# A change to a kernel

A Trainium2 kernel in raw Bass. Each change is traced through the code before it is run; then its result is given, and at the end why.

## The inputs

From the reference program:

~~~python
D_MODEL = 1024
BATCH = 1
SEQ = 512
DEPTH = 2
DEEPNORM_ALPHA = (2 * DEPTH) ** 0.25
DEEPNORM_BETA = (8 * DEPTH) ** -0.25
LN_EPS = 1e-5
ROPE_THETA = 500000.0
ROPE_FRACTION = 4
RWKV_HEAD_DIM = 64
RWKV_DIM = D_MODEL // 2
RWKV_HEADS = RWKV_DIM // RWKV_HEAD_DIM
DECAY_LORA = max(32, int(round(1.8 * D_MODEL ** 0.5 / 32)) * 32)
ICLR_LORA = max(32, int(round(1.8 * D_MODEL ** 0.5 / 32)) * 32)
GATE_LORA = max(32, int(round(0.6 * D_MODEL ** 0.8 / 32)) * 32)
RWKV_GN_EPS = 64e-5
RWKV_PROJ_COLS = 3 * RWKV_DIM + DECAY_LORA + ICLR_LORA + GATE_LORA
MOBA_HEAD_DIM = 128
MOBA_WIDTH = D_MODEL - RWKV_DIM
MOBA_HEADS = MOBA_WIDTH // MOBA_HEAD_DIM
MOBA_BLOCK = 256
MOBA_TOPK = 3
MOBA_Q_CHUNK = 16
AB_IN_COLS = RWKV_PROJ_COLS + 3 * MOBA_WIDTH
AB_OUT_COLS = RWKV_DIM + MOBA_WIDTH
DIL_PAIRS = ((128, 1), (512, 4), (2048, 16))
DIL_GROUPS = len(DIL_PAIRS)
DIL_HEAD_DIM = 128
DIL_HEADS = D_MODEL // DIL_HEAD_DIM
C_WIDTH = DIL_HEADS * DIL_HEAD_DIM
def setup_inputs(seed=0):
    out = dict(first_inputs(seed))
    for name, value in second_inputs(seed + 1).items():
        if name != "x":
            out[name + "_2"] = value
    return out
def setup_inputs(seed=0):
    import zlib
    import numpy as np
    out = dict(_drawn_inputs(seed))
    spreads = {}
    factors = {'ab_w_up': 8.0,
     'ab_a0': 6.435,
     'ab_k_k': 156.455,
     'ab_k_a': 8.0,
     'ab_lnx_g': 8.0,
     'ab_lnx_b': 8.0,
     's5_lambda_re_2': 200.0,
     'mix_gain_2': 3.59,
     'ln_mix_post_2': 3.131,
     'ln_ffn_pre_2': 3.376,
     'ln_ffn_post_2': 48.163,
     's5_lambda_im_2': 24.221,
     's5_b_re_2': 33.704,
     's5_b_im_2': 34.184,
     's5_c_re_2': 34.68,
     's5_c_im_2': 33.864,
     's5_log_dt_2': 24.345}
    for name, (base, spread) in spreads.items():
        noise = np.random.default_rng([zlib.crc32(name.encode()), seed]).standard_normal(out[name].shape)
        drawn = base * np.exp(spread * noise) if base else spread * noise
        out[name] = jnp.asarray(drawn.astype(out[name].dtype))
    for name, factor in factors.items():
        out[name] = (out[name] * factor).astype(out[name].dtype)
    return out
~~~

## The kernel

This version passes the check below. Parts that the changes do not touch are left out, as marked.

~~~python
from collections import namedtuple
from contextlib import ExitStack
import numpy as np
import concourse.bass as bass
from concourse import mybir
F32 = mybir.dt.float32
F32R = mybir.dt.float32r
BF16 = mybir.dt.bfloat16
ALU = mybir.AluOpType
ACT = mybir.ActivationFunctionType
AX = mybir.AxisListType
P = 128
# ... lines 13 to 20 left out
C = 64
NCH = T // C
# ... lines 23 to 35 left out
    at, out = 0, {}
# ... lines 37 to 77 left out
    both = lambda m: np.concatenate([m, m], 0)
# ... lines 79 to 98 left out
class Core:
    def __init__(self, nc, io, ctx):
# ... lines 101 to 113 left out
        at, size = at_of("W"), KT * P * 4
# ... lines 115 to 119 left out
        self.banks = ctx.enter_context(nc.psum_tensor("banks", [P, 8, T], F32))
        self.psum = [self.banks[:, i, :] for i in range(8)]
# ... lines 122 to 161 left out
    def __init__(self, core, name, at=None, end=None):
        core.stage += 1
        self.core, self.nc, self.tag = core, core.nc, f"{name}{core.stage}_"
        self.ctx = ExitStack()
        self.own, self.cleared = [], []
        self.at, self.end = at_of("S") if at is None else at, end_of("W") if end is None else end
# ... lines 168 to 178 left out
        at, self.at = self.at, self.at + (n + 31) // 32 * 32
        assert self.at <= self.end, (self.tag, name, self.at - self.end)
        return self.nc.alloc_sbuf_tensor_at(self.tag + name, shape, dt, offset=at)
    def placed(self, name, shape, at, dt=F32):
# ... lines 183 to 189 left out
        self.cleared, self.core.to_clear = self.core.to_clear, []
# ... lines 191 to 207 left out
def inv_root(act, out, src, sem, bias=0.0, scale=1.0):
    done(act, act.activation(out, src, ACT.Ln, bias=bias, scale=scale), sem)
# ... lines 210 to 220 left out
class Plain(Evac):
    def __init__(self, Z, off=0):
        self.Z, self.off = Z, off
    def act(self, act, core, b, i):
        act.activation(self.Z[:, b + self.off, :], core.bank(i), ACT.Copy).then_inc(core.freed(i), 1)
# ... lines 226 to 247 left out
    def __init__(self, hh, hl, n, before=None):
        self.hh, self.hl, self.before = hh, hl, before
# ... lines 250 to 272 left out
class Gated(Evac):
    pair = 2
    def __init__(self, hh, hl, rms, before=None):
        self.hh, self.hl, self.rms, self.before = hh, hl, rms, before
# ... lines 277 to 281 left out
    def act(self, act, core, b, i):
# ... lines 283 to 289 left out
        act.activation(self.hh[:, m, :], self.prod[:], ACT.Copy).then_inc(self.s.hidden_hi, 1)
# ... lines 291 to 311 left out
class Shift(Evac):
    def __init__(self, Z, at, order, params_in, tiles):
        self.Z, self.at, self.order, self.params_in, self.tiles = Z, at, order, params_in, tiles
# ... lines 315 to 319 left out
    def act(self, act, core, b, i):
# ... lines 321 to 324 left out
        act.activation(self.tmp[b % 2][:, 1:T + 1], core.bank(i), ACT.Copy).then_inc(core.freed(i), 1)
# ... lines 326 to 340 left out
class MobaTiles(Evac):
    def __init__(self, Z, at):
        self.Z, self.at = Z, at
# ... lines 344 to 346 left out
    def act(self, act, core, b, i):
        h, r = divmod(b, 3)
        act.activation(self.Z[:, 15 + 4 * r + h, :], core.bank(i), ACT.Copy, scale=1.0 if r else P ** -0.5).then_inc(core.freed(i), 1)
# ... lines 350 to 366 left out
class Moba:
    FROM = 3
    def __init__(self, core, st, Z, O, tiles, cast):
        self.core, self.Z, self.O, self.tiles, self.cast = core, Z, O, tiles, cast
# ... lines 371 to 379 left out
        core, s = self.core, self.s
# ... lines 381 to 390 left out
        core, s = self.core, self.s
# ... lines 392 to 399 left out
    def turn(self, pe, i, h, qb):
        core, s = self.core, self.s
# ... lines 402 to 408 left out
        core, s = self.core, self.s
# ... lines 410 to 417 left out
    def pe(self, pe, j):
        if self.item(j - 1):
            self.turn(pe, *self.item(j - 1))
# ... lines 421 to 428 left out
    def act(self, act, j):
        core, s = self.core, self.s
        if self.item(j - 2) and self.item(j - 2)[2] == NT - 1:
            i, h, qb = self.item(j - 2)
            act.wait_ge(s.mixed, i + 1)
            act.activation(self.O[:, 4 + h, :], core.psum[6], ACT.Copy).then_inc(s.mixed_out, 1)
        if self.item(j - 1):
# ... lines 436 to 440 left out
            act.activation(self.probt[:, 0:n], core.psum[4][:, 0:n], ACT.Copy).then_inc(s.turned_out, 1)
        if self.item(j):
            i, h, qb = self.item(j)
            if qb == 0:
# ... lines 445 to 447 left out
                act.activation(self.vtok[h % 2], core.psum[5].rearrange("p (b k) -> p b k", k=P), ACT.Copy).then_inc(s.vtok_out, 1)
# ... lines 449 to 454 left out
        core, s = self.core, self.s
# ... lines 456 to 464 left out
class RwkvInputs:
    def __init__(self, core, st, Z, small, norm, gate, AR, elast, shift, moba):
        self.core, self.Z, self.shift, self.moba, self.norm = core, Z, shift, moba, norm[:]
# ... lines 468 to 483 left out
        core, s = self.core, self.s
# ... lines 485 to 522 left out
    def act(self, act, j):
        core, s, Z = self.core, self.s, self.Z
# ... lines 525 to 552 left out
        if j == 26:
# ... lines 554 to 558 left out
            for c in range(4):
                act.wait_ge(s.gate_in, c + 1)
                act.activation(self.gate[:, c, :], core.bank(self.moba.b0 + 23 + c), ACT.Copy).then_inc(s.gate_out, 1)
    def dve(self, dve, j):
        core, s, k, a, kk = self.core, self.s, self.k, self.a, self.kk
# ... lines 564 to 584 left out
        if j == 23:
            dve.wait_ge(s.kk_sum, 4)
            dve.tensor_scalar(self.norm, core.banks[:, 3:7, :], 1e-24, None, ALU.max).then_inc(s.clamped, 1)
# ... lines 588 to 618 left out
        self.core = core
# ... lines 620 to 633 left out
        core = self.core
# ... lines 635 to 637 left out
        core = self.core
# ... lines 639 to 648 left out
class LayerNorm:
    shifts = True
    def __init__(self, core, st, tag, gain, bias, parts, rms=False, spill=None):
        self.core, self.gain, self.bias, self.spill = core, gain, bias, spill
# ... lines 653 to 664 left out
    def mean_of(self, k, cols):
# ... lines 666 to 669 left out
        return self.core.banks[:, SHIFT_BANK:MEAN_BANK + 1, HALVES[0]]
# ... lines 671 to 673 left out
        core = self.core
# ... lines 675 to 682 left out
        core = self.core
# ... lines 684 to 687 left out
        core = self.core
# ... lines 689 to 711 left out
        core, s, Y = self.core, self.s, self.core.Y
# ... lines 713 to 726 left out
        core, s = self.core, self.s
# ... lines 728 to 735 left out
        core, s, Y, line = self.core, self.s, self.core.Y, self.core.line
# ... lines 737 to 746 left out
        core, s, line = self.core, self.s, self.core.line
# ... lines 748 to 795 left out
        core, s, Y, line = self.core, self.s, self.core.Y, self.core.line
# ... lines 797 to 859 left out
class RmsPost:
    shifts = False
    def __init__(self, core, st, tag, post, parts=None, pre=None, restored=None):
        self.core, self.post, self.pre, self.restored = core, post, pre, restored
# ... lines 864 to 875 left out
        core = self.core
# ... lines 877 to 893 left out
        core, s = self.core, self.s
# ... lines 895 to 901 left out
        core, s, line = self.core, self.s, self.core.line
# ... lines 903 to 907 left out
    def act_last(self, act, evac, whole):
        core, s, line = self.core, self.s, self.core.line
        def square(h):
            i, cols = self.b0 + KD - 1 + h, HALVES[h]
            if isinstance(evac, Plain):
                act.activation(core.Y[:, KD - 1, cols], core.bank(i)[:, cols], ACT.Copy).then_inc(core.freed(i), 1)
# ... lines 914 to 919 left out
        def high(i):
            k, cols = self.items[i]
            act.wait_ge(s.x, i + 1)
            act.activation(self.xh[:, k, cols], core.X[:, k, cols], ACT.Copy, scale=core.param(self.pre, k)).then_inc(self.src_hi, 1)
# ... lines 924 to 942 left out
        core, s, X, Y, line = self.core, self.s, self.core.X, self.core.Y, self.core.line
# ... lines 944 to 1003 left out
class Split:
    items = None
    late = None
    def __init__(self, st, src, parts, landed=None):
        self.src, self.landed = src, landed
# ... lines 1009 to 1011 left out
    def high(self, act, k):
        if self.landed:
            act.wait_ge(self.landed[k], 16)
        act.activation(self.xh[:, k, :], self.src[:, k, :], ACT.Copy).then_inc(self.src_hi, 1)
# ... lines 1016 to 1024 left out
class Begun:
# ... lines 1026 to 1028 left out
        self.src, self.begun, self.rest, self.last = src, begun, rest, last
# ... lines 1030 to 1032 left out
    def high(self, act, k):
        act.activation(self.xh[:, k, :], self.src[:, k, :], ACT.Copy).then_inc(self.src_hi, 1)
# ... lines 1035 to 1041 left out
        self.src_lo, self.before = lo, before
# ... lines 1043 to 1047 left out
    def __init__(self, core, st, tag, n_blocks, kts, segments, source, norm=None, beside=(), ring=GEMM_BANKS, ahead=()):
        self.core, self.source, self.norm, self.beside = core, source, norm, beside
# ... lines 1050 to 1070 left out
class Chain:
    def __init__(self, core, st, parts, aside=None, aside_at=8, split_before=False, split_on=False, begun=None, onward=None, entered=False):
        self.core, self.parts, self.aside, self.aside_at = core, parts, aside, aside_at
# ... lines 1074 to 1077 left out
        self.paces = {}
    def slot(self, u):
        return self.core.w_hi[u % SLOTS], self.core.w_lo[u % SLOTS]
    def load(self, sp, u):
        core = self.core
# ... lines 1083 to 1085 left out
        ups = self.paces.get(u)
# ... lines 1087 to 1089 left out
        for i, (sem, upto) in enumerate(ups):
            rows = slice(i * P // PIECES, (i + 1) * P // PIECES)
# ... lines 1092 to 1094 left out
        core, upto = self.core, min(self.splits + RAW, len(self.core.stream))
        for u in range(core.n_loaded, upto):
            self.load(sp, u)
        core.n_loaded = upto
    def high(self, act, u):
        core = self.core
        n = core.stream[u][1] * P
        more = sum(PIECES - 1 for p in core.in_pieces if p % RAW == u % RAW and p <= u)
        act.wait_ge(core.w_landed[u % RAW], 16 * (u // RAW + 1 + more))
        act.activation(core.w_hi[u % SLOTS][:, 0:n], core.raw[u % RAW][:, 0:n], ACT.Copy).then_inc(core.hi_ready, 1)
    def low(self, dve, u):
        core = self.core
# ... lines 1107 to 1110 left out
    def act(self, act):
        core, first = self.core, self.parts[0].source
# ... lines 1113 to 1120 left out
        for part in self.parts:
# ... lines 1122 to 1124 left out
            for j in range(part.n):
                u = part.u0 + j
                if part.norm and j == part.n - 1:
# ... lines 1128 to 1130 left out
                    continue
# ... lines 1132 to 1150 left out
    def dve(self, dve):
        core, first = self.core, self.parts[0].source
# ... lines 1153 to 1164 left out
        for part in self.parts:
# ... lines 1166 to 1169 left out
            for j in range(part.n):
                u = part.u0 + j
                if part.norm and j == part.n - 1:
# ... lines 1173 to 1177 left out
                    continue
# ... lines 1179 to 1207 left out
    def pe(self, pe):
        core = self.core
        if self.begun:
            self.begun.pe(pe)
        for part in self.parts:
# ... lines 1213 to 1217 left out
            for j in range(part.n_outer, part.n):
                u = part.u0 + j
                b, i = divmod(j, part.U)
                if self.entered and u == self.u0:
                    continue
# ... lines 1223 to 1226 left out
                if part.norm and b == KD - 1:
                    self.in_halves(pe, part, j, before)
                    continue
# ... lines 1230 to 1253 left out
        core, (xh, xl) = self.core, self.onward
        u, bank = core.n_units, GEMM_BANKS[core.ring_at]
# ... lines 1256 to 1265 left out
    def in_halves(self, pe, part, j, before):
        core, src, u, i = self.core, part.source, part.u0 + j, j % part.U
        banks = core.bank(part.b0 + KD - 1), core.bank(part.b0 + KD)
        hi, lo = self.slot(u)
        def products(h, k):
            w, kk, cols = slice(k * P, (k + 1) * P), before + k, HALVES[h]
            bank, last = banks[h][:, cols], i == part.U - 1 and k == part.kts[i] - 1
# ... lines 1273 to 1290 left out
    def by_items(self, pe, part):
        core, src = self.core, part.source
        units = range(part.n_outer)
        banks = [core.bank(part.b0 + i) for i in units]
        for n, (k, cols) in enumerate(src.items):
            w, last = slice(k * P, (k + 1) * P), n == len(src.items) - 1
            for i in units:
# ... lines 1298 to 1303 left out
                pe.matmul(banks[i][:, cols], hi[:, w], src.xh[:, k, cols], start=n == 0, stop=False, skip_group_check=True)
                pe.matmul(banks[i][:, cols], lo[:, w], src.xh[:, k, cols], start=False, stop=False, skip_group_check=True)
# ... lines 1306 to 1308 left out
            for i in units:
                hi, lo = self.slot(part.u0 + i)
                mm = pe.matmul(banks[i][:, cols], hi[:, w], src.xl[:, k, cols], start=False, stop=last, skip_group_check=True)
# ... lines 1312 to 1314 left out
        core, part = self.core, self.parts[0]
        src, bank, w = part.source, core.bank(part.b0 + i), slice(k * P, (k + 1) * P)
# ... lines 1317 to 1319 left out
            pe.wait_ge(core.split_ready, part.u0 + i + 1)
            self.bank_for(pe, part.b0 + i)
        pe.wait_ge(src.src_hi, n + 1)
        pe.matmul(bank, hi[:, w], src.xh[:, k, :], start=n == 0, stop=False)
        pe.matmul(bank, lo[:, w], src.xh[:, k, :], start=False, stop=False)
        pe.wait_ge(src.src_lo, n + 1)
        pe.matmul(bank, hi[:, w], src.xl[:, k, :], start=False, stop=False)
    def rest(self, pe, part):
        core, src = self.core, part.source
        units = range(part.n_outer)
        banks = [core.bank(part.b0 + i) for i in units]
        for k in src.rest:
            n, w = src.order.index(k), slice(k * P, (k + 1) * P)
            pe.wait_ge(src.src_hi, n + 1)
            for i in units:
                hi, lo = self.slot(part.u0 + i)
                pe.matmul(banks[i], hi[:, w], src.xh[:, k, :], start=False, stop=False)
                pe.matmul(banks[i], lo[:, w], src.xh[:, k, :], start=False, stop=False)
            pe.wait_ge(src.src_lo, n + 1)
            for i in units:
                hi, lo = self.slot(part.u0 + i)
                mm = pe.matmul(banks[i], hi[:, w], src.xl[:, k, :], start=False, stop=n == KD - 1)
                if n == KD - 1:
                    mm.then_inc(core.unit_used, 1)
    def outer(self, pe, part):
        if self.begun and part is self.parts[0]:
            self.rest(pe, part)
            return
        core, src = self.core, part.source
        units = range(part.n_outer)
        banks = [core.bank(part.b0 + i) for i in units]
        if part.u0 and isinstance(src, Split):
            keep_busy(core, pe, SHIFT_BANK, 3)
        for k in range(KD):
            w = slice(k * P, (k + 1) * P)
            for i in units:
                hi, lo = self.slot(part.u0 + i)
                if k == 0:
                    pe.wait_ge(core.split_ready, part.u0 + i + 1)
                    self.bank_for(pe, part.b0 + i)
                if i == 0:
                    pe.wait_ge(src.src_hi, k + 1)
                pe.matmul(banks[i], hi[:, w], src.xh[:, k, :], start=k == 0, stop=False)
                pe.matmul(banks[i], lo[:, w], src.xh[:, k, :], start=False, stop=False)
            for side, steps in part.ahead:
                if k < len(steps):
                    side.middle(pe, steps[k][0])
            pe.wait_ge(src.src_lo, k + 1)
            for i in units:
                hi, lo = self.slot(part.u0 + i)
                mm = pe.matmul(banks[i], hi[:, w], src.xl[:, k, :], start=False, stop=k == KD - 1)
                if k == KD - 1:
                    mm.then_inc(core.unit_used, 1)
            for side, steps in part.ahead:
                if k < len(steps):
                    side.pe(pe, steps[k][0])
                    for j in steps[k][1:]:
                        side.middle(pe, j)
                        side.pe(pe, j)
    def run(self, st, pool=None, sync_first=None, sync=None, scalar_first=None, scalar_last=None):
        block = st.block(pool)
        @block.sync
        def _(sp):
            if sync_first:
                sync_first(sp)
            self.loads(sp)
            if sync:
                sync(sp)
        @block.scalar
        def _(act):
            if scalar_first:
                scalar_first(act)
            self.act(act)
            if scalar_last:
                scalar_last(act)
        @block.vector
        def _(dve):
            self.dve(dve)
        @block.tensor
        def _(pe):
# ... lines 1400 to 1406 stand in the diff
    timed = lambda c: half(c % 2)
    tokens = lambda ap: ap.rearrange("p c n t -> p (c n t)").rearrange("p (a n e t) -> p a n e t", a=2, n=NCH, e=2)
    tok_of = lambda ap, c, e, n: tokens(ap)[timed(c), c // 2, n, e]
    heads = [(2 * q + b, q, b, e) for q in range(2) for b in range(2) for e in range(2)]
    chunked = lambda ap: ap.rearrange("p c (n t) -> p c n t", t=C)
    grouped = lambda ap: ap.rearrange("p c t -> p (c t)").rearrange("p (a h e m t) -> p a h e m t", a=2, h=2, e=2, t=C)
    groups = [(a, h) for a in range(2) for h in range(2)]
    of_head = lambda ap, c, e, n: ap[timed(c), c // 2, n // 4, e, n % 4]
    of_chunk = lambda ap, n: ap[:, :, n // 4, :, n % 4, :]
    paired = lambda ap: ap.rearrange("p (q b) t -> p q b t", b=2)
    rows = lambda ap: ap.rearrange("p b m t -> p (b m t)")
    tokB, tokK = (st.placed(n, [P, 4, NCH, C], at_of("S") + (8 + 4 * i) * TILE) for i, n in enumerate(("tokB", "tokK")))
    tokA = st.placed("tokA", [P, 4, NCH, C], LINE_AT(0))
    tokV = chunked(Z[:, 8:12, :])
    Q = st.placed("Q", [P, 2, 2, 4, C], Z1_AT + 13 * TILE)
    states, SAs = Q[:, 0], Q[:, 1]
    squares = st.placed("squares", [P, T], Z1_AT + 12 * TILE)
    inverse, starts, centred = (st.placed(n, shape, at_of("Y") + i * TILE) for n, i, shape in
                                (("inverse", 4, [P, 2, T]), ("starts", 6, [P, 2, 4, C]), ("centred", 7, [P, P])))
    r, k, v = Z[:, 0:4, :], Z[:, 4:8, :], Z[:, 8:12, :]
    lw, a, kk = Z[:, 15:19, :], Z[:, 19:23, :], Z[:, 23:27, :]
    at, rt = AR[:, :, :, 0, :], AR[:, :, :, 1, :]
    bt, kt, bonus = chunked(a), chunked(k), O[:, 0:4, :]
    Nt, X, XT = grouped(kk), grouped(k), grouped(Y[:, 0:4, :])
    Arb, Aak, Ark = grouped(lw), grouped(a), grouped(r)
    s = st.sems("copied bonus_ready preset shifted gated gate_scaled const_ready "
                "tok tok_out pairs masked x_first "
                "q_ready q_out x_prod x_sum x_turned "
                "d_ready d_out xd_ready xd_out a_ready a_out sa_ready sa_out h_ready h_out start_ready states_in y_ready y_out "
                "squared var log inv y_scaled", "rwkv_")
    PAIR_BANKS, TOK_BANKS = (slice(0, 2), slice(2, 4)), (slice(4, 6), slice(6, 8))
    PAIR_BANK, TOK_BANK = ((0, 1), (2, 3)), ((4, 5), (6, 7))
    Q_BANK, X_BANK, D_BANKS, XD_BANKS = (6, 7), (2, 3), (4, 5, 4, 5), (0, 1, 4, 5)
    SA_BANKS, H_BANKS, Y_BANKS = slice(0, 2), slice(2, 4), slice(4, 6)
    H_BANK, Y_BANK, VAR_BANK = (2, 3), (4, 5), 6
    TOK = [("b", 0), ("k", 0), ("a", 0), ("b", 1), ("k", 1), ("a", 1), ("v", 0), ("v", 1)]
    TOK_IN = {"b": bt, "k": kt, "a": at, "v": chunked(v)}
    TOK_OUT = {"b": tokB, "k": tokK, "a": tokA, "v": tokV}
    tok_at = lambda what, a: TOK.index((what, a)) + 1
    SPANS = [(0, 1), (2, 3), (4, 5), (6,), (7,)]
    DONE = [2, 4, 6, 7, 8]
    def span_of(flat, i, n=None):
        if len(SPANS[i]) == 1:
            return flat[:, 256 * (i % 2):256 * (i % 2) + 256].rearrange("p (c t) -> p c t", t=C)
        both = flat.rearrange("p (c n t) -> p c n t", n=2, t=C)
        return both if n is None else both[:, :, n % 2]
    def chunks_of(ap, i):
        n = SPANS[i][0]
        return ap[:, :, n] if len(SPANS[i]) == 1 else ap[:, :, n:n + 2]
    two_banks = lambda banks: core.banks[:, banks, 0:2 * C].rearrange("p b (q t) -> p q b t", t=C)
    def lvl(name, i):
        m = core.const(name)[:, i * C:(i + 1) * C]
        return m.rearrange("p (o u t) -> p o u t", o=1, u=1).broadcast_to([P, 2, 4, C])
    in_group = lambda bank: core.psum[bank].rearrange("p (e m t) -> p e m t", e=2, t=C)
    of_bank = lambda e, m: slice((4 * e + m) * C, (4 * e + m + 1) * C)
# ... lines 1462 to 1469 stand in the diff
    level0 = core.const("lmask")[:, 0:C].bitcast(mybir.dt.uint32).rearrange("p (o u t) -> p o u t", o=1, u=1).broadcast_to([P, 2, 4, C])
    MASKED = [3, 6, 8, 10, 13, 16, 18, 20]
    def scalar(act):
        for c in range(2):
            act.activation(bonus[:, c, :], core.psum[3 + c], ACT.Copy).then_inc(s.copied, 1)
        for a_, h in groups:
            act.activation(XT[:, a_, h], lvl("lmask", 6), ACT.Copy).then_inc(s.preset, 1)
        for i, (what, c) in enumerate(TOK):
            act.wait_ge(s.tok, i + 1)
            if what == "v":
                act.wait_ge(s.bonus_ready, 2)
            act.activation(TOK_OUT[what][:, 2 * c:2 * c + 2], core.banks[:, TOK_BANKS[i % 2], :].rearrange("p b (n t) -> p b n t", t=C),
                           ACT.Copy).then_inc(s.tok_out, 1)
            if 2 <= i < 5:
                chain.high(act, u0 + i - 2)
        act.wait_ge(s.bonus_ready, 2)
        for c in range(4):
            act.activation(O[:, c, :], O[:, c, :], ACT.Identity, bias=core.param("gnb", c)).then_inc(s.shifted, 1)
            act.wait_ge(s.d_ready, c + 1)
            act.activation(Aak[:, groups[c][0], groups[c][1]], in_group(D_BANKS[c]), ACT.Copy).then_inc(s.d_out, 1)
        for c in range(4):
            act.wait_ge(s.xd_ready, c + 1)
            act.activation(Aak[:, groups[c][0], groups[c][1]], in_group(XD_BANKS[c]), ACT.Copy).then_inc(s.xd_out, 1)
        for k in source.begun:
            source.high(act, k)
        def answer(n):
            act.wait_ge(s.y_ready, n + 1)
            banks = H_BANKS if n == NCH - 1 else Y_BANKS
            act.activation(paired(at[:, :, n]), two_banks(banks), ACT.Copy).then_inc(s.y_out, 1)
        def square(n):
            i = min(n // 2, 3) + (n == 7)
            if i:
                act.wait_ge(s.var, i if i < 4 else 3)
            act.wait_ge(s.y_out, n + 1)
            act.activation(span_of(squares, i, n), at[:, :, n], ACT.Square).then_inc(s.squared, 1)
        def logs(i):
            inv = span_of(inverse[:, i % 2], i)
            act.wait_ge(s.var, i + 1)
            if i > 1:
                act.wait_ge(s.y_scaled, 3 * (i - 2) + 1)
            width = 4 * C * len(SPANS[i])
            src = core.psum[VAR_BANK][:, 0:width]
            src = src.rearrange("p (c t) -> p c t", t=C) if len(SPANS[i]) == 1 else src.rearrange("p (c n t) -> p c n t", n=2, t=C)
            act.activation(inv, src, ACT.Ln, bias=core.param("eps_gn"), scale=1.0 / 64).then_inc(s.log, 1)
            act.wait_ge(s.log, i + 1)
            act.activation(inv, inv, ACT.Exp, scale=-0.5).then_inc(s.inv, 1)
        for n in range(NCH):
            answer(n)
            if n in (2, 4, 6):
                logs(n // 2 - 1)
            square(n)
            for c in {2: (0,), 3: (1, 2, 3)}.get(n, ()):
                act.wait_ge(s.gated, c + 1)
                act.activation(gate[:, c, :], gate[:, c, :], ACT.Copy, scale=core.param("gng", c)).then_inc(s.gate_scaled, 1)
        logs(3)
        logs(4)
        act.wait_ge(s.y_scaled, 3 * len(SPANS))
    def vector(dve):
        dve.tensor_tensor(bonus[:, 2:4], core.banks[:, 5:7, :], v[:, 2:4], ALU.mult).then_inc(s.bonus_ready, 1)
        dve.scalar_tensor_tensor(centred[:], core.const("blk"), -1.0 / 64, ident, ALU.mult, ALU.add).then_inc(s.const_ready, 1)
        def products(p):
            return core.banks[:, PAIR_BANKS[p % 2], :].rearrange("p b (m u) -> p b m u", u=P)
        for a_ in range(2):
            for h in range(2):
                p, g = 4 * a_ + h, 2 * a_ + h
                pairs = products(p)
                dve.wait_ge(s.pairs, p + 1)
                dve.tensor_tensor(Nt[:, a_, h], pairs[:, :, :, 0:C], lvl("rmask", 0), ALU.mult).then_inc(s.masked, 1)
                dve.tensor_tensor(Arb[:, a_, h], pairs[:, :, :, C:P], lvl("rmask", 1), ALU.mult).then_inc(s.masked, 1)
                dve.wait_ge(s.preset, g + 1)
                dve.copy_predicated(XT[:, a_, h], level0, pairs[:, :, :, 0:C]).then_inc(s.masked, 1)
            if not a_:
                dve.wait_ge(s.copied, 2)
                dve.tensor_tensor(bonus[:, 0:2], bonus[:, 0:2], v[:, 0:2], ALU.mult).then_inc(s.bonus_ready, 1)
            dve.wait_ge(s.tok, tok_at("b", a_))
            for h in range(2):
                p = 4 * a_ + 2 + h
                pairs = products(p)
                dve.wait_ge(s.pairs, p + 1)
                dve.tensor_tensor(Aak[:, a_, h], pairs[:, :, :, 0:C], lvl("rmask", 2), ALU.mult).then_inc(s.masked, 1)
                dve.tensor_tensor(Ark[:, a_, h], pairs[:, :, :, C:P], lvl("rmask", 3), ALU.mult).then_inc(s.masked, 1)
            dve.wait_ge(s.tok, tok_at("k", a_))
            dve.wait_ge(s.masked, MASKED[4 * a_ + 1])
            for h in range(2):
                dve.transpose(rows(X[:, a_, h]), rows(XT[:, a_, h])).then_inc(s.x_first, 1)
        for n in range(1, 22):
            if n <= 20:
                l, c = divmod(n + 3, 4)
                dve.wait_ge(s.q_ready, n)
                if n > 2:
                    dve.wait_ge(s.x_prod, n - 2)
                dve.tensor_tensor(Q[:, c % 2], in_group(Q_BANK[c % 2]), lvl("lmaskt", l), ALU.mult).then_inc(s.q_out, 1)
            if n > 1:
                c = (n - 2) % 4
                view, g = in_group(X_BANK[c % 2]), groups[c]
                dve.wait_ge(s.x_prod, n - 1)
# ... lines 1566 to 1574 left out
        def question(n):
# ... lines 1576 to 1579 left out
            asked = core.banks[:, pair, 2 * C * i:2 * C * i + 2 * C].rearrange("p b (q t) -> p q b t", t=C)
            dve.tensor_tensor(paired(at[:, :, n]), asked, before, ALU.mult).then_inc(s.a_out, 1)
        def told(n):
            dve.wait_ge(s.sa_ready, n)
            dve.tensor_tensor(paired(SAs[:, n % 2]), two_banks(SA_BANKS), of_chunk(Aak, n), ALU.add).then_inc(s.sa_out, 1)
        def state(n):
            new = states[:, (n + 1) % 2]
            dve.wait_ge(s.h_ready, n + 1)
# ... lines 1588 to 1598 left out
        def finish(i, step):
            y, inv = chunks_of(at, i), span_of(inverse[:, i % 2], i)
            o, g = chunks_of(chunked(O[:, 0:4, :]), i), chunks_of(chunked(gate), i)
            if step == 0:
                dve.wait_ge(s.inv, i + 1)
                dve.tensor_tensor(y, y, inv, ALU.mult).then_inc(s.y_scaled, 1)
            if step == 1:
                dve.wait_ge(s.gate_scaled, 4)
                dve.wait_ge(s.y_scaled, 3 * i + 1)
                dve.tensor_tensor(y, y, g, ALU.mult).then_inc(s.y_scaled, 1)
            if step == 2:
                dve.wait_ge(s.y_scaled, 3 * i + 2)
                dve.tensor_tensor(o, o, y, ALU.add).then_inc(s.y_scaled, 1)
        question(1)
        question(2)
        state(0)
        start(1)
        question(3)
        question(4)
        told(1)
        gated(0)
        state(1)
        start(2)
        source.low(dve, 4)
        source.low(dve, 5)
        told(2)
        question(5)
        question(6)
        source.low(dve, 6)
        state(2)
        start(3)
        gated(1)
        told(3)
        question(7)
        gated(2)
        state(3)
        start(4)
        gated(3)
        told(4)
        source.low(dve, 7)
        finish(0, 0)
        state(4)
        start(5)
        told(5)
        state(5)
        start(6)
        finish(0, 1)
        told(6)
        finish(0, 2)
        finish(1, 0)
        state(6)
        start(7)
        told(7)
        for i, steps in ((1, (1, 2)), (2, (0, 1, 2)), (3, (0, 1, 2)), (4, (0, 1, 2))):
            for step in steps:
                finish(i, step)
    def tensor(pe):
        def pair(p, of, a_, h):
            banks = PAIR_BANK[p % 2]
            if p == 1:
                pe.wait_ge(s.copied, 1)
            if p > 1:
                pe.wait_ge(s.masked, MASKED[p - 2])
            for m in range(4):
                for b in range(2):
                    c, n = 2 * a_ + b, 4 * h + m
                    for e in range(2):
                        mm = pe.matmul(core.psum[banks[e]][timed(c), m * P:(m + 1) * P], of[half(e), c, n],
                                       AR[half(e), c, n].rearrange("p a t -> p (a t)"), start=True, stop=True)
            mm.then_inc(s.pairs, 1)
        def tok(i):
            what, a_ = TOK[i]
            banks, src = TOK_BANK[i % 2], TOK_IN[what]
            if i < 2:
                pe.wait_ge(s.copied, 2)
                pe.wait_ge(s.bonus_ready, 1)
            else:
                pe.wait_ge(s.tok_out, i - 1)
            if what == "v":
                pe.wait_ge(s.const_ready, 1)
# ... lines 1679 to 1686 stand in the diff
            pe.wait_ge(s.masked, MASKED[4 * a_ + 2 + h])
            pe.wait_ge(s.tok_out, tok_at("v", a_))
            if g > 1:
                pe.wait_ge(s.d_out, g - 1)
            for b, m, e in in_chunk:
                c, n = 2 * a_ + b, 4 * h + m
                mm = pe.matmul(core.psum[D_BANKS[g]][timed(c), of_bank(e, m)], of_head(Aak, c, e, n), tok_of(tokV, c, e, n), start=True, stop=True)
            mm.then_inc(s.d_ready, 1)
        pair(0, bt, 0, 0)
        pair(1, bt, 0, 1)
        tok(0)
        tok(1)
        pair(2, kt, 0, 0)
        pair(3, kt, 0, 1)
        tok(2)
        pair(4, bt, 1, 0)
        pair(5, bt, 1, 1)
        tok(3)
        tok(4)
        pair(6, kt, 1, 0)
        pair(7, kt, 1, 1)
        tok(5)
        tok(6)
        tok(7)
        for g in range(2):
            values_in(g)
        def level_products(n, g):
            last = n > 16
            a_, h = groups[g]
            pe.wait_ge(s.q_out, n)
            if n > 4:
                pe.wait_ge(s.x_turned, n - 4)
            if n > 2:
                pe.wait_ge(s.x_sum, n - 2)
            for b, m, e in in_chunk:
                rows_ = timed(b)
                q, xt = Q[rows_, g % 2, e, m], XT[rows_, a_, h, e, m]
                mm = pe.matmul(core.psum[X_BANK[g % 2]][rows_, of_bank(e, m)], q if last else xt, xt if last else q, start=True, stop=True)
            mm.then_inc(s.x_prod, 1)
        n = 0
        for l in range(1, 6):
            for g in range(4):
                n += 1
                a_, h = groups[g]
                pe.wait_ge(s.x_first, g + 1)
                if n < 3:
                    pe.wait_ge(s.tok_out, 8)
                if l > 1:
                    pe.wait_ge(s.x_sum, n - 4)
                if n > 2:
                    pe.wait_ge(s.q_out, n - 2)
                for b, m, e in in_chunk:
                    rows_ = timed(b)
                    mm = pe.matmul(core.psum[Q_BANK[g % 2]][rows_, of_bank(e, m)], Nt[rows_, a_, h, e, m], X[rows_, a_, h, e, m], start=True, stop=True)
                mm.then_inc(s.q_ready, 1)
                if n > 1:
                    if n < 4:
                        pe.wait_ge(s.masked, MASKED[-1])
                    level_products(n - 1, (g - 1) % 4)
                if n in (5, 7):
                    pe.wait_ge(s.masked, MASKED[-1])
                    values_in((n - 1) // 2)
        level_products(n, 3)
        for g, (a_, h) in enumerate(groups):
            pe.wait_ge(s.x_sum, 17 + g)
            pe.wait_ge(s.d_out, 4)
            for b, m, e in in_chunk:
                rows_ = timed(b)
                mm = pe.matmul(core.psum[XD_BANKS[g]][rows_, of_bank(e, m)], XT[rows_, a_, h, e, m], Aak[rows_, a_, h, e, m], start=True, stop=True)
            mm.then_inc(s.xd_ready, 1)
        def asked(ns, banks):
            for i, n in enumerate(ns):
                for c, q, b, e in heads:
                    mm = pe.matmul(core.psum[banks[b]][half(e), (2 * i + q) * C:(2 * i + q + 1) * C], tok_of(tokA, c, e, n), of_head(XT, c, e, n),
                                   start=True, stop=True)
            mm.then_inc(s.a_ready, 1)
        def told(n):
            pe.wait_ge(s.a_out, n)
            pe.wait_ge(s.h_out, n)
            for c, q, b, e in heads:
                mm = pe.matmul(core.psum[e][timed(c), q * C:(q + 1) * C], at[half(e), c, n], states[half(e), n % 2, c], start=True, stop=True)
            mm.then_inc(s.sa_ready, 1)
        answers = lambda n, c, e: SAs[timed(c), n % 2, c - c % 2 + e] if n else of_head(Aak, c, e, 0)
# ... lines 1770 to 1773 left out
        def state_answers(n):
# ... lines 1775 to 1778 left out
            mm.then_inc(s.h_ready, 1)
# ... lines 1780 to 1792 left out
        def y_answers(n):
            for c, q, b, e in heads:
                mm = pe.matmul(y_at(n, q, b, e), answers(n, c, e), of_head(Arb, c, e, n), start=False, stop=True, skip_group_check=True)
            mm.then_inc(s.y_ready, 1)
# ... lines 1797 to 1862 left out
        self.core, self.x = core, x
# ... lines 1864 to 1872 left out
        core, s, x, l = self.core, self.s, self.x, self.l
# ... lines 1874 to 1883 left out
        core, s, x, l, cum, parts, mid = self.core, self.s, self.x, self.l, self.cum, self.parts, self.mid
# ... lines 1885 to 1914 left out
class Forget:
    FROM = 8
    def __init__(self, core, st, q, k, v, gates, at):
        self.core, self.q, self.k, self.v, self.gates = core, q, k, v, gates
# ... lines 1919 to 1935 left out
        core, s = self.core, self.s
# ... lines 1937 to 1948 left out
    def turn(self, pe, i):
        core, s = self.core, self.s
# ... lines 1951 to 1960 left out
        core, s = self.core, self.s
# ... lines 1962 to 1971 left out
    def answer(self, pe, j):
# ... lines 1973 to 1975 left out
        if 1 <= i <= 16:
            self.turn(pe, i - 1)
# ... lines 1978 to 1985 left out
    def act(self, act, j):
        core, s = self.core, self.s
        i = self.item(j)
        if 0 <= i < 2:
            act.wait_ge(s.vturned, i + 1)
            act.activation(self.vtok[i][:], core.psum[7].rearrange("p (b k) -> p b k", k=P), ACT.Copy).then_inc(s.vtok_out, 1)
        if 1 <= i <= 16:
# ... lines 1993 to 1996 left out
            act.activation(self.probt[:, 0:(qb + 1) * P], core.psum[7][:, 0:(qb + 1) * P], ACT.Copy).then_inc(s.turned_out, 1)
# ... lines 1998 to 2006 left out
        if 1 <= i <= 16:
# ... lines 2008 to 2010 left out
            act.activation(self.v[rows, h // 2, qb * P:(qb + 1) * P], core.psum[7][rows, 0:P], ACT.Copy).then_inc(s.mixed_out, 1)
# ... lines 2012 to 2014 left out
        core, s = self.core, self.s
# ... lines 2016 to 2031 left out
        at = at_of("H") + 2 * PIECE[1] * TILE
# ... lines 2033 to 2035 left out
class Prepare:
    LOGS, SUMS, CONV = 19, 20, 21
    def __init__(self, core, st, Z, scan, to):
        self.core, self.Z, self.scan, self.to = core, Z, scan, to
        self.s = st.sems("log logsig b conv delta", "late_")
    def act(self, act, j):
        core, s, tmp, f = self.core, self.s, self.to.first, self.Z[:, 2:4, :]
# ... lines 2043 to 2050 left out
    def dve(self, dve, j):
        core, s, tmp, b, f = self.core, self.s, self.to.first, self.to.b, self.Z[:, 2:4, :]
# ... lines 2053 to 2059 left out
        if 0 <= c < 3:
            conv, z = self.to.conv[:, c, :], self.Z[:, 10 + c, :]
# ... lines 2062 to 2068 left out
    def pool(self, gp):
        s, b = self.s, self.to.b
        gp.wait_ge(s.b, 2)
        for i, (m, to) in enumerate(((1, self.to.first), (2, self.to.second))):
            if i:
                gp.wait_ge(self.scan.s.x_used, 6)
            d, bb = Hgrn.blocks(to[:], m), Hgrn.blocks(b[:], m)
# ... lines 2076 to 2098 left out
class Mlstm:
    PAIRED = (0, 2, 1, 3)
    def __init__(self, core, st, Z, source, low, conv, at):
        self.core, self.Z, self.conv = core, Z, conv
# ... lines 2103 to 2111 left out
        self.s = st.sems("rows_out rows_in lows_in ones conv sig silu vt tok_out scores diag weight weight_done heads_sum low_out den_out inv h_out", "ml_")
# ... lines 2113 to 2125 left out
    def turn(self, pe):
        core, s, ml = self.core, self.s, slice(32, 36)
# ... lines 2128 to 2135 left out
    def score(self, pe, i):
        core, s = self.core, self.s
# ... lines 2138 to 2140 left out
        if i == 0:
            pe.wait_ge(s.silu, 2)
            pe.wait_ge(s.tok_out, 5)
# ... lines 2144 to 2150 left out
        core, s = self.core, self.s
# ... lines 2152 to 2160 left out
    def values(self, act):
        core, s = self.core, self.s
        for h in range(4):
            c, rows = h // 2, HALF_ROWS[h % 2]
            act.wait_ge(s.vt, c + 1)
            act.activation(self.vaug[:, h, :, rows], core.psum[3 + c].rearrange("p (b k) -> p b k", k=P)[:, :, rows], ACT.Copy).then_inc(s.tok_out, 1)
        act.wait_ge(s.vt, 3)
        act.activation(self.gtok[:], core.psum[5][:, 0:4 * NT].rearrange("p (b k) -> p b k", k=4), ACT.Copy).then_inc(s.tok_out, 1)
# ... lines 2169 to 2175 left out
    def weight(self, act, i):
# ... lines 2177 to 2180 left out
        if i == 0:
            act.wait_ge(s.tok_out, 5)
# ... lines 2183 to 2186 left out
        core, s = self.core, self.s
# ... lines 2188 to 2218 left out
        core, s = self.core, self.s
# ... lines 2220 to 2232 left out
        core, s = self.core, self.s
# ... lines 2234 to 2236 left out
class Hgrn:
    LEVELS = (1, 2, 4, 8, 16, 32)
    def __init__(self, core, st, Z, made):
        self.core, self.b = core, made.b
        at = lambda n, i, shape: st.placed("hg_" + n, [P, 2, *shape], at_of("S") + i * TILE)
        self.kk, self.ke = at("k", 0, [T]), at("ke", 4, [T])
        self.W = [at(f"W{i}", 8 + 4 * i, [T]) for i in range(2)]
        self.qe, self.S = at("qe", 2, [T]), at("S", 6, [NCH, C])
# ... lines 2245 to 2249 left out
        self.s = st.sems("k rest decays last qe_done ke_done delta expd half pairs masked "
                         "tok tok_out products states o_ready o_out", "hg_")
# ... lines 2252 to 2256 left out
    def values_out(self, act, c):
        act.wait_ge(self.s.tok, c + 1)
        act.activation(self.tokV[:, c], self.core.psum[c].rearrange("p (n t) -> p n t", t=C), ACT.Copy).then_inc(self.s.tok_out, 1)
    def keys_out(self, act, c):
        act.wait_ge(self.s.tok, 3 + c)
        act.activation(self.tokK[:, c], self.core.psum[2].rearrange("p (n t) -> p n t", t=C), ACT.Copy).then_inc(self.s.tok_out, 1)
# ... lines 2263 to 2275 left out
    def out(self, act, c):
        act.wait_ge(self.s.o_ready, 1)
        act.activation(self.core.Y[:, 2 + c, :], self.core.psum[c], ACT.Copy).then_inc(self.s.o_out, 1)
# ... lines 2279 to 2313 left out
    def gather(self, dve, i):
        core, s = self.core, self.s
        m = 6 if i == 0 else i - 1
        mask = core.const("lmask")[:, m * C:(m + 1) * C].rearrange("p (o t) -> p o t", o=1)
        bank = core.banks[:, 0:2, :].rearrange("p c (n t) -> p (c n) t", t=C)
        to = self.S[:].rearrange("p c n t -> p (c n) t")
        dve.wait_ge(s.pairs, i + 1)
        if i == 0:
            dve.tensor_tensor(to, bank, mask.broadcast_to([P, 2 * NCH, C]), ALU.mult).then_inc(s.masked, 1)
        else:
# ... lines 2324 to 2326 left out
            dve.copy_predicated(later(to), later(mask.bitcast(mybir.dt.uint32)).broadcast_to([P, 2 * NCH, C // (2 * m), m]),
                                later(bank)).then_inc(s.masked, 1)
    def states(self, dve):
        core, s = self.core, self.s
# ... lines 2331 to 2342 left out
    def diagonal(self, pe):
        pe.wait_ge(self.s.tok_out, 2)
# ... lines 2345 to 2351 left out
    def turn_keys(self, pe, c):
        pe.wait_ge(self.s.ke_done, 1)
        if c:
            pe.wait_ge(self.s.tok_out, 3)
# ... lines 2356 to 2367 left out
    def products(self, pe):
        core, s = self.core, self.s
        pe.wait_ge(s.tok_out, 4)
# ... lines 2371 to 2378 left out
        core, s = self.core, self.s
# ... lines 2380 to 2392 left out
class HeadTiles(Evac):
# ... lines 2394 to 2399 left out
    def timed(r, ap):
        return ap.rearrange("p (b i c) -> p b c i", b=NT, c=4) if r == 0 else ap.rearrange("p (j c) -> p c j", c=4) if r < 3 else ap
# ... lines 2402 to 2405 left out
    def act(self, act, core, b, i):
# ... lines 2407 to 2416 left out
        act.activation(self.laid(r, z), self.timed(r, core.bank(i)), ACT.Copy, scale=P ** -0.5 if r < 3 else 1.0).then_inc(core.freed(i), 1)
    def dve(self, dve, core, b, i):
# ... lines 2419 to 2423 left out
        laid, timed = (lambda ap: self.laid(r, ap)), (lambda ap: self.timed(r, ap))
# ... lines 2425 to 2428 left out
        dve.tensor_tensor(laid(self.cs), laid(z), timed(core.const("ropec", rows)), ALU.mult).then_inc(self.s.turned, 1)
        dve.wait_ge(self.s.swapped, n + 1)
        dve.tensor_tensor(laid(self.sn), laid(self.sw), timed(core.const("ropes", rows)), ALU.mult).then_inc(self.s.turned, 1)
        dve.wait_ge(self.s.turned, 2 * n + 2)
        dve.tensor_tensor(z, self.cs, self.sn, ALU.add).then_inc(self.s.roped, 1)
class Dilated:
# ... lines 2435 to 2440 left out
        self.core, self.ring = core, ring
# ... lines 2442 to 2449 left out
        self.tiles = HeadTiles(self)
# ... lines 2451 to 2462 left out
        at = self.STATS + 8 * ("negmax", "sum", "lse", "other", "factor").index(kind)
        return self.band[h % 2][:, at:at + 8]
    def score(self, pe, h, r):
        core, s, identb = self.core, self.s, self.core.mask("identb")
# ... lines 2467 to 2478 left out
        both = [core.masks[:, m:m + 2 * P] for m in masks]
# ... lines 2480 to 2494 left out
        core, s, v = self.core, self.s, self.tile(h, 4)
# ... lines 2496 to 2505 left out
        core, s = self.core, self.s
# ... lines 2507 to 2512 left out
    def turn(self, pe, h, n):
        core, s = self.core, self.s
# ... lines 2515 to 2540 left out
    def pe(self, pe, j):
        for h, n in self.heads_at(j, (6, 7, 8)):
            self.turn(pe, h, n)
# ... lines 2544 to 2558 left out
    def act(self, act, j):
# ... lines 2560 to 2564 left out
        for h, _ in self.heads_at(j, (1,)):
# ... lines 2566 to 2568 left out
            act.activation(self.rekeyed.rearrange("p (c j) -> p c j", c=4), self.tile(h, 3).rearrange("p (j c) -> p c j", c=4),
                           ACT.Copy).then_inc(s.rekeyed, 1)
        for h, half in self.heads_at(j, (4, 5)):
# ... lines 2572 to 2574 left out
            to = self.vres if half else self.vnat
            act.activation(to, core.psum[5].rearrange("p (b k) -> p b k", k=P), ACT.Copy).then_inc(s.vtok_out, 1)
        for h, n in self.heads_at(j, (6, 7, 8)):
# ... lines 2578 to 2581 left out
            act.activation(self.probt[:, cols], core.psum[4][:, cols], ACT.Copy).then_inc(s.turned_out, 1)
        for h, r in self.heads_at(j, (0, 1, 2, 3)):
# ... lines 2584 to 2587 left out
            for e in range(2):
# ... lines 2589 to 2591 left out
                to = (self.band if i < 4 else self.res)[h % 2]
                ins = act.activation(to[:, at:at + n], bank[:, 2 * e * P:2 * e * P + n], ACT.Exp, bias=self.stat(h, "negmax")[:, i:i + 1],
# ... lines 2594 to 2598 left out
        for h, _ in self.heads_at(j, (9,)):
            act.wait_ge(s.mixed, 3 * h + 3)
            act.activation(self.in_time(self.xh[:, h, :]), self.result(), ACT.Copy).then_inc(s.src_hi, 1)
# ... lines 2602 to 2721 left out
class HeadNorms:
# ... lines 2723 to 2750 left out
    def total(self, pe, k):
# ... lines 2752 to 2754 left out
        else:
            pe.wait_ge(self.hgrn.s.tok_out, 4)
# ... lines 2757 to 2779 left out
def late_mixers(core, st, Z, gates, made, chain, restore):
# ... lines 2781 to 2966 left out
    def tensor(pe):
        hgrn.turn_values(pe, 0)
        hgrn.turn_values(pe, 1)
        mlstm.turn(pe)
# ... lines 2971 to 3142 left out
class S5Scan:
# ... lines 3144 to 3186 left out
    def act(self, act, j):
        if j == self.TURN_AT:
# ... lines 3189 to 3191 left out
            for rows, to in (HALF_ROWS, HALF_ROWS[::-1]):
                act.dma_start(turned[to, :, :], u[rows, :, :]).then_inc(self.s.u_turned, 16)
# ... lines 3194 to 3491 left out
~~~

## The check

Each version is built for the chip and then run in the instruction-level simulator with its race detector on. The run must end, and the outputs must be finite and agree with the reference within bounds. A version can fail by a data race, a semaphore race, a deadlock, NaN or inf, wrong values, a read of memory that it has not written, or a refusal by the build. The simulator fills memory that was never written with NaN and refuses most reads of bytes that still belong to an earlier tile. The race detector takes semaphore waits and drains, with what follows from them, as order. Queue order serves between TensorE's matmuls and transposes, except in the row-tile case below; on another engine it does not order a compute instruction's write after an earlier compute instruction's read, whatever the distance. It also counts as data races, when nothing orders them, two engines on one PSUM bank and 32-partition quadrant, reads included; two matmuls from different row tiles of one tiling mode into one bank and quadrant; and two Pool instructions in which different Q7 cores both read or both write the same 16 partitions, the cores being counted from each operand's start partition. A wait on an engine's compute instruction covers its earlier compute instructions. Most reads of SBUF or PSUM bytes last written under another tensor's name are refused, padding included.

## Change 1, to the kernel above

~~~diff
--- before.py
+++ after.py
@@ -1400,7 +1400,7 @@
             self.pe(pe)
 DECAY = float(np.exp(-0.5))
 Programs = namedtuple("Programs", "act dve pe")
-PIECES = 4
+PIECES = 1
 def rwkv(core, st, Z, O, gate, AR, elast, chain, mixed):
     nc, Y = core.nc, core.Y
     half = lambda e: slice(64 * e, 64 * e + 64)
@@ -1462,8 +1462,7 @@
     in_chunk = [(b, m, e) for e in range(2) for m in range(4) for b in range(2)]
     source, u0 = mixed.source, mixed.u0
     ident = core.const("ident")
-    paces = [(s.h_ready, 1), (s.sa_ready, 1), (s.h_ready, 2), (s.y_ready, 1), (s.sa_ready, 2), (s.h_ready, 3),
-             (s.y_ready, 2), (s.sa_ready, 3), (s.h_ready, 4), (s.y_ready, 3), (s.sa_ready, 4), (s.h_ready, 5)]
+    paces = [(s.y_ready, 7), (s.y_ready, 8), (s.y_ready, 8)]
     for i in range(RAW):
         chain.paces[u0 + RAW + i] = [paces[PIECES * i + j] for j in range(PIECES)]
         core.in_pieces.append(u0 + RAW + i)
@@ -1679,8 +1678,13 @@
             turn = centred[:] if what == "v" else ident
             for n in range(NCH):
                 for b in range(2):
-                    c = 2 * a_ + b
-                    mm = pe.matmul(core.psum[banks[n // 4]][timed(c), n % 4 * P:(n % 4 + 1) * P], src[:, c, n], turn, start=True, stop=True)
+                    c, out = 2 * a_ + b, core.psum[banks[n // 4]][timed(b)]
+                    if n % 2:
+                        mm = pe.matmul(out[:, n % 4 * P:(n % 4 + 1) * P], src[:, c, n], turn, start=True, stop=True)
+                        continue
+                    for e in range(2):
+                        mm = pe.matmul(out[:, n % 4 * P + 64 * e:n % 4 * P + 64 * e + 64], src[half(e), c, n], turn[half(e), half(e)],
+                                       start=True, stop=True)
             mm.then_inc(s.tok, 1)
         def values_in(g):
             a_, h = groups[g]
~~~

### Trace

1. The diff, hunk by hunk.
 - `PIECES` goes from 4 to 1. It sets how many row slices a paced weight load uses, and it enters `more` in `Chain.high`.
 - `paces` shrinks from twelve pairs to three, all on `s.y_ready` (7, 8, 8). It touches `chain.paces` and the sync queue's waits.
 - In `tok(i)`, each even `n` now issues two matmuls per `b`, one per half `e`. Operands are `src[half(e), c, n]` and `turn[half(e), half(e)]`. The output is 64 columns of `core.psum[banks[n // 4]][timed(b)]`, in banks 4 to 7. Odd `n` keeps the single matmul over 128 partitions.

2. Does `paces` still have enough entries? The old list had 12 entries and the loop read index `4 * i + j` for i in `range(RAW)`, j up to 3. Twelve entries fit RAW = 3, which agrees with TOK units 2, 3 and 4 calling `chain.high(act, u0 + i - 2)`, three units. Now the index is `1 * i + 0`, so 0, 1, 2, in a list of three. No index fails.

3. Do the landed counts agree with one piece? `load` enumerates `ups` and slices rows `i * P // PIECES` to `(i + 1) * P // PIECES`; with one entry that is rows 0 to 128. `high` waits for `16 * (u // RAW + 1 + more)`, and `more` sums `PIECES - 1` = 0 for every entry of `core.in_pieces`. One transfer per unit adds 16, so the count matches. The lines 1083 to 1085, 1087 to 1089 and 1092 to 1094, which hold the slot wait, are left out; the whole-unit arithmetic is consistent in what is printed.

4. Can a wait on `s.y_ready` at 7 or 8 hang? `y_answers(n)` increments it once, by `mm.then_inc(s.y_ready, 1)`, and `answer(n)` waits for `n + 1` up to n = 7, so the total is 8 and the values are reached. Something inside the block would have to need units u0+3 to u0+5 before answer 7. The printed `scalar(act)` calls `chain.high` only for u0, u0+1 and u0+2, and the printed vector program calls only `source.low` on the source. No printed instruction of the block depends on the delayed loads. They merely come later than before, so the reads of the raw slots that the earlier paces followed are also behind them. This suspicion closes.

5. The operands of the new matmuls. For a = 0, i = 0, `what` is "b", `src` is `bt` = `chunked(a)`, `banks` = (4, 5). For n = 0, b = 0: c = 0, `out` = bank 4, partitions 0 to 63. With e = 0 the stationary is `bt[0:64, 0, 0]`, 64 partitions by 64 columns, the moving is `ident[0:64, 0:64]`, output columns 0 to 63. With e = 1 the stationary is `bt[64:128, 0, 0]`, the moving `ident[64:128, 64:128]`, output columns 64 to 127. Both operands start on the same partition, 0 or 64, and contraction is 64 on each side. `pair` already slices `of[half(e), c, n]` the same way, from the same kinds of view. Legal shapes, and no new bytes are read: the halves lie inside what the single matmul read.

6. Are the values the same? The old product had column t of `turn` spanning all 128 rows. The split drops `turn[0:64, 64:128]` and its mirror. For `ident` these are zero. For "v", `centred` is `blk * (-1/64) + ident`, and the 1/64 factor and the 64-wide heads point to a block-diagonal `blk`; its definition is left out. Each product is a closed group with `start=True, stop=True`, so a cleared bit in the bank harms no later accumulation. Nothing printed makes the values wrong by arithmetic alone.

7. Does the split place two row tiles in one bank and quadrant? The row tile is set by the start partition of the contraction operands: the Trainium skill's tensor engine page says the row comes from where `lhsT` and `rhs` start in SBUF and the column from where the output starts in PSUM. For n = 0, b = 0:
 - e = 0: rows 0 to 63, so row tile 0; output bank 4, partitions 0 to 63 (quadrants 0 and 1), columns 0 to 63.
 - e = 1: rows 64 to 127, so row tile 64; output bank 4, the same partitions 0 to 63, columns 64 to 127.
 Both are 64 by 64 tiles, one tiling mode. The columns are disjoint, but the bank and the quadrants are the same. The PSUM page states that different row tiles may not access one PSUM bank at the same time and that software must synchronise them; measured, two such writes into one bank and quadrant raise the collision error or give silently wrong sums.

8. Does something order the pair? Between the two calls there is only the Python loop `for e in range(2)`. There is no `wait_ge`; the only increment, `mm.then_inc(s.tok, 1)`, comes after all of the unit's matmuls. Both instructions sit next to each other on the TensorE queue, and queue order does not serve across row tiles. The waits at the head of `tok` (`s.copied` and `s.bonus_ready`, or `s.tok_out`, and for "v" `s.const_ready`) come before both. So the pair is unordered on every schedule.

9. Does the same happen elsewhere in the unit? At n = 2, b = 1: c = 1, bank 4, partitions 64 to 127, columns 256 to 319 from row tile 0 and 320 to 383 from row tile 64; the same clash in quadrants 2 and 3. At n = 6: bank 5, again both row tiles. All eight units of `TOK` contain it. The odd n matmuls use all 128 rows, a different tiling mode, and do not by themselves supply a wait.

10. Contrast with the neighbours that are tiled by rows. `pair` sends e = 0 and e = 1 to `banks[e]`, separate banks. `values_in` and `level_products` take rows `timed(b)` and write partitions `timed(b)`, separate quadrants. `asked` takes rows by `c` and writes `banks[b]`; `told` takes `half(e)` and writes `psum[e]`. Each of these keeps row tiles apart by bank or quadrant. The new `out` depends on `b` and `n` only, not on `e`, so it is the one place where the separation is missing.

11. The entry into the first unit: `tok(0)` follows `pair(1)`, whose row tiles wrote banks 2 and 3, while `tok(0)` writes 4 and 5. No earlier clash arises there, so the first fault is the first e pair of `tok(0)`.

12. Weighing. The pacing hunks close on step 3's counts and step 4's reachable semaphore values, with the slot wait unseen. The split in `tok` keeps the values but puts two row tiles into the same bank and quadrants with no wait between. It is certain and is met near the start of the block, before any later load is paced. The forecast is a data race on a PSUM bank between two TensorE writes.

Verdict before the run: it fails with a data race (chance of passing: 4 in 100).

### Result

The version failed with a data race.

~~~text
PsumBankConflict: PSUM bank conflict (core 0): PE WRITE(banks) and the earlier PE WRITE(banks) both use PSUM bank 4, partitions 0-31, and nothing orders them: the earlier instruction is PE instruction #833 and engine PE is only synchronized with PE instructions through #800. PSUM collision: two Tensor Engine matmuls from different row tiles (stationary operands at SBUF partitions 0 and 64, tiling mode 64x64) write the same PSUM bank quadrant (partitions 0-63 and 0-63) without ordering. The PE array runs different row tiles of one tiling mode concurrently; on trn2 this is NRT error 1004 (PSUM_COLLISION) at 4 or more fp32 columns per matmul and silently wrong sums at 1-2 columns.
Prior Instruction I-3165 :  PE Matmult wait:S[first2_rwkv_bonus_ready]>=1 out=[dt.float32@banks_set+2048:[[4096, 64], [1, 64]]] in=[dt.float32@consts_49_set:[[3816, 64], [1, 64]], dt.float32@Z1_82_set+9728:[[13824, 64], [1, 64]]] start_tensor_calc=True stop_tensor_calc=True tile_size=(64, 64) tile_position=(0, 0) 
Current Instruction I-3166 :  PE Matmult out=[dt.float32@banks_set+2112:[[4096, 64], [1, 64]]] in=[dt.float32@consts_49_set+244288:[[3816, 64], [1, 64]], dt.float32@Z1_82_set+894464:[[13824, 64], [1, 64]]] start_tensor_calc=True stop_tensor_calc=True tile_size=(64, 64) tile_position=(64, 0) 
~~~

## Trying a fix

Steps 7 and 8 found this fault: I-3165 and I-3166 are the e = 0 and e = 1 matmuls of `tok(0)` at n = 0, b = 0, in bank 4, partitions 0-63, tile positions (0, 0) and (64, 0). A repair can supply a completion wait between the row tiles.

~~~diff
--- before.py
+++ after.py
@@ -1475,5 +1475,5 @@
             act.activation(XT[:, a_, h], lvl("lmask", 6), ACT.Copy).then_inc(s.preset, 1)
         for i, (what, c) in enumerate(TOK):
-            act.wait_ge(s.tok, i + 1)
+            act.wait_ge(s.tok, 2 * (i + 1))
             if what == "v":
                 act.wait_ge(s.bonus_ready, 2)
@@ -1541,5 +1541,5 @@
                 dve.wait_ge(s.copied, 2)
                 dve.tensor_tensor(bonus[:, 0:2], bonus[:, 0:2], v[:, 0:2], ALU.mult).then_inc(s.bonus_ready, 1)
-            dve.wait_ge(s.tok, tok_at("b", a_))
+            dve.wait_ge(s.tok, 2 * tok_at("b", a_))
             for h in range(2):
                 p = 4 * a_ + 2 + h
@@ -1548,5 +1548,5 @@
                 dve.tensor_tensor(Aak[:, a_, h], pairs[:, :, :, 0:C], lvl("rmask", 2), ALU.mult).then_inc(s.masked, 1)
                 dve.tensor_tensor(Ark[:, a_, h], pairs[:, :, :, C:P], lvl("rmask", 3), ALU.mult).then_inc(s.masked, 1)
-            dve.wait_ge(s.tok, tok_at("k", a_))
+            dve.wait_ge(s.tok, 2 * tok_at("k", a_))
             dve.wait_ge(s.masked, MASKED[4 * a_ + 1])
             for h in range(2):
@@ -1677,14 +1677,16 @@
                 pe.wait_ge(s.const_ready, 1)
             turn = centred[:] if what == "v" else ident
-            for n in range(NCH):
-                for b in range(2):
-                    c, out = 2 * a_ + b, core.psum[banks[n // 4]][timed(b)]
-                    if n % 2:
-                        mm = pe.matmul(out[:, n % 4 * P:(n % 4 + 1) * P], src[:, c, n], turn, start=True, stop=True)
-                        continue
-                    for e in range(2):
-                        mm = pe.matmul(out[:, n % 4 * P + 64 * e:n % 4 * P + 64 * e + 64], src[half(e), c, n], turn[half(e), half(e)],
-                                       start=True, stop=True)
-            mm.then_inc(s.tok, 1)
+            for e in range(2):
+                for n in range(NCH):
+                    for b in range(2):
+                        c, out = 2 * a_ + b, core.psum[banks[n // 4]][timed(b)]
+                        if n % 2 == 0:
+                            mm = pe.matmul(out[:, n % 4 * P + 64 * e:n % 4 * P + 64 * e + 64], src[half(e), c, n], turn[half(e), half(e)],
+                                           start=True, stop=True)
+                        elif e:
+                            mm = pe.matmul(out[:, n % 4 * P:(n % 4 + 1) * P], src[:, c, n], turn, start=True, stop=True)
+                mm.then_inc(s.tok, 1)
+                if e == 0:
+                    pe.wait_ge(s.tok, 2 * i + 1)
         def values_in(g):
             a_, h = groups[g]
~~~

Each unit now issues its eight row-tile-0 matmuls, waits for the last of them, and only then issues row tile 64 and the full-height ones. `s.tok` rises by two per unit, to 16, and its three printed waits are doubled; `tok_out` counts stay. Reuse of a bank two units later still waits on `s.tok_out`. The risks are a left-out waiter on `s.tok`, and a pacing fault that the first one hid. Both seem unlikely. Chance of passing: 80 in 100.

The patched version passed the check.

The pass confirms that the wait on `s.tok` at `2 * i + 1` and the three doubled waits build, run and keep the values; no chip ran it. It cures the fault rather than quieting the check. It gives up the overlap of the two row tiles, and the odd `n` matmuls, which needed no such order, now wait too. That no left-out line waits on `s.tok` was a guess. The pacing hunks were never run alone.

## Why change 1 failed

The PSUM page of the Trainium skill gives the rule that decides: different row tiles may not write one bank and quadrant at the same time, and software has to order them. Disjoint columns do not help. Before the change each output block came from one 128-row matmul, so no second row tile existed. A chip would be harmed: the page measures error 1004 at 4 or more fp32 columns per matmul, and these write 64.

The trace in hindsight. The forecast was right, and steps 7 and 8 decided it.

One claim in step 10 is wider than the print: "it is the one place where the separation is missing" covers `y_at` and the left-out lines around it. The listed contrasts recount correctly. Step 6 rested on the left-out `blk`, and step 3 on the left-out load lines.

The patched version settles these for the check: it keeps `PIECES = 1` and the three late `y_ready` paces, and units 6 and 7 still split `centred` by halves at even `n`. So the pacing does not hang there, and the dropped cross blocks leave the outputs within bounds.

To carry over. When a TensorE matmul is split by contraction rows into separate row tiles, check that the output bank or quadrant depends on the same index as the rows, or that a completion wait or an explicit drain stands between the tiles. Disjoint columns of one bank and queue order do not separate them.
